# A change to a kernel

A Trainium2 kernel in raw Bass. Each change is traced through the code before it is run; then its result is given, and at the end why.

## The inputs

From the reference program:

~~~python
D_MODEL = 2048
BATCH = 1
SEQ = 256
DEPTH = 2
CHUNK = 64
N_MEM = 256
N_BRANCH = 4
BRANCH_WIDTH = D_MODEL // 4
HEAD_DIM = 128
N_HEADS = BRANCH_WIDTH // HEAD_DIM
IDX_HEADS = 8
IDX_DIM = 64
TOPK_MAX = 256
Q_BLOCK = 128
ROPE_BASE = 10000.0
EPS = 1e-6
W = BRANCH_WIDTH
SPLIT_SIZES = (W, W, W, W, IDX_HEADS * IDX_DIM, IDX_DIM, IDX_HEADS,
               W, W, W, W,
               W, W, W, W,
               W, W,
               N_BRANCH * D_MODEL)
IN_WIDTH = sum(SPLIT_SIZES)
DEPTH_2 = 1
MLA_HEADS = 8
Q_LORA = 512
KV_LORA = 512
QK_NOPE = 128
QK_ROPE = 64
V_DIM = 128
ROPE_THETA = 10000.0
DIL_HEADS = 8
DIL_DIM = 128
DIL_PATTERNS = ((128, 1), (512, 4), (2048, 16))
DIL_BLOCK = 64
N_BRANCH_2 = 2
D_FF = -(-8 * D_MODEL // (3 * 256)) * 256
RMS_EPS = 1e-6
NEG_INF = -1e30
D_IN = Q_LORA + KV_LORA + QK_ROPE + 3 * DIL_HEADS * DIL_DIM + N_BRANCH_2 * D_MODEL
_drawn_inputs = setup_inputs
def setup_inputs(seed=0):
    out = dict(first_inputs(seed))
    for name, value in second_inputs(seed + 1).items():
        if name != "x":
            out[name + "_2"] = value
    return out
def setup_inputs(seed=0):
    import zlib
    import numpy as np
    out = dict(_drawn_inputs(seed))
    spreads = {}
    factors = {'qk_norm_g': 8.0,
     'ret_norm_g': 4.703,
     'hgrn_norm_g': 5.03,
     'g_mix_2': 4.705,
     'b_gate_2': 8.0,
     'g_cq_2': 8.0,
     'g_ckv_2': 8.0,
     'g_q_nope_2': 8.0,
     'g_q_rope_2': 8.0,
     'g_k_nope_2': 8.0,
     'g_k_rope_2': 8.0,
     'g_q_dil_2': 8.0,
     'g_k_dil_2': 8.0,
     'g_ffn_2': 8.0}
    for name, (base, spread) in spreads.items():
        noise = np.random.default_rng([zlib.crc32(name.encode()), seed]).standard_normal(out[name].shape)
        drawn = base * np.exp(spread * noise) if base else spread * noise
        out[name] = jnp.asarray(drawn.astype(out[name].dtype))
    for name, factor in factors.items():
        out[name] = (out[name] * factor).astype(out[name].dtype)
    return out
~~~

## The kernel

This version passes the check below. Parts that the changes do not touch are left out, as marked.

~~~python
from contextlib import ExitStack
import numpy as np
import concourse.bass as bass
from concourse import mybir
F32 = mybir.dt.float32
F32R = mybir.dt.float32r
U8 = mybir.dt.uint8
ALU = mybir.AluOpType
ACT = mybir.ActivationFunctionType
AX = mybir.AxisListType.X
P = 128
D = 2048
# ... lines 13 to 26 left out
RING = 4
WIDE_RING = 6
WIDE = 2 * NB
STEPS = KD // 2
N_FF = 5632 // NB
FF, FF_PLAIN = 3, 2
PANEL_EVENTS = (0, 1, FF)
# ... lines 34 to 48 left out
class Block:
# ... lines 50 to 58 left out
    def chunks(self):
        return sum(4 if s in self.seven else 2 for s in range(STEPS)) if self.kind == "panel" else self.kt // self.ck
# ... lines 61 to 63 left out
def stream():
    out = []
    for l in range(DEPTH):
        for i, n in enumerate(("mk", "mv")):
            out.append(Block((n, l), ("mem", l), i * NB, "y", 0, KD, "kv"))
    for l in range(DEPTH):
# ... lines 70 to 76 left out
        for br in BRANCHES:
            for n in range(4):
# ... lines 79 to 83 left out
                out.append(Block(("merge", l, br, n), ("branch", l, BRANCH_ROW[br]), n * NB, "y", SLOT[br], 4, "merge0" if br == BRANCHES[0] else "merge"))
        for n in range(4):
            out.append(Block(("out", l, n), ("out", l), n * NB, "y", 0, KD, "add"))
# ... lines 87 to 93 left out
    for br, half in (("d", 1), ("l", 0)):
        for n in range(4):
            out.append(Block(("gate", 2, br, n), ("in2",), G2 + half * D + n * NB, "x", 0, KD, "bias"))
            out.append(Block(("merge", 2, br, n), ("dil",) if br == "d" else ("mla",), n * NB, "y", SLOT[br], 8, "merge0" if br == "d" else "merge"))
    for n in range(4):
        out.append(Block(("out", 2, n), ("o2",), n * NB, "y", 0, KD, "add"))
    def gt(j):
        return [Block(("gt", j), ("gu",), j * NB, "x", 0, KD, "gt")]
    def up(j):
        return [Block(("up", j), ("gu",), (N_FF + j) * NB, "x", 0, KD, "up")]
    def pair(j):
        return [Block(("panel", FF, "f", j), ("gu",), j * NB, "x", 0, KD, "panel", WIDE)]
    def down(j):
        return [Block(("down", j, n), ("down", j), n * NB, "y", 4 * (j % 2), 4, "add") for n in range(4)]
    for j in range(FF_PLAIN):
        out += gt(j) + up(j)
    for j in range(FF_PLAIN, N_FF):
        out += down(j - 2) + pair(j)
    out += down(N_FF - 2) + down(N_FF - 1)
    at, g, uses = 0, 1, [0, 0]
    panels = {b.name for b in out if b.kind == "panel"}
    for b in out:
        b.first = at
        at += b.chunks
        b.wide = b.kind == "panel" or (b.name[0] == "down" and b.name[1] > 0) or (b.name[0] == "merge" and b.name[1] < DEPTH and ("panel", *b.name[1:3], b.name[3] // 2) in panels)
        b.before = tuple(uses)
# ... lines 120 to 126 left out
BLOCKS = stream()
N_CHUNKS = BLOCKS[-1].end
def in_units():
    units, loads = [], []
    for b, blk in enumerate(BLOCKS):
# ... lines 132 to 144 left out
UNITS, LOADS = in_units()
assert len(UNITS) == N_CHUNKS
SUMS = [(b, s) for b, what, s, _ in UNITS if what == "sums24"]
SUMS_N = {x: i for i, x in enumerate(SUMS)}
LOAD_SUMS = {(b, 2 * s + j): i for (b, s), i in SUMS_N.items() for j in range(2)}
SUMS_UNIT = {(b, s): c for c, (b, what, s, _) in enumerate(UNITS) if what == "sums24"}
PANELS = [b for b, blk in enumerate(BLOCKS) if blk.kind == "panel"]
PANEL_N = {b: i for i, b in enumerate(PANELS)}
FIRST_PANEL = {l: min(b for b in PANELS if BLOCKS[b].name[1] == l) for l in PANEL_EVENTS}
LAST_PANEL = {l: max(b for b in PANELS if BLOCKS[b].name[1] == l) for l in PANEL_EVENTS}
FORMS_DONE = {l: sum(len(SEVENS[m]) for m in PANEL_EVENTS[:i + 1]) for i, l in enumerate(PANEL_EVENTS)}
FF_PANEL = {b: i for i, b in enumerate(b for b in PANELS if BLOCKS[b].name[1] == FF)}
STEM_END = {b: SUMS_UNIT[b, BLOCKS[b].seven[-1]] for b in PANELS}
STEM_ENDS = {c: b for b, c in STEM_END.items()}
def in_slots(wide, width):
    slots, prev, count = [], [], []
    last = [-1] * WIDE_RING
    n = [0] * WIDE_RING
    for i, w in enumerate(wide):
        ring = WIDE_RING if w else RING
        k = min(range(0, ring, width), key=lambda x: last[x]) if i % width == 0 else slots[-1] + 1
        slots.append(k)
        prev.append(last[k])
        count.append(n[k])
        last[k] = i
        n[k] += 1
    return slots, prev, count
FIRST_WIDE = {l: BLOCKS[FIRST_PANEL[l]].first for l in PANEL_EVENTS}
U_SLOT, U_PREV, _n = in_slots([BLOCKS[b].wide and not any(c in range(n, n + RING) for n in FIRST_WIDE.values()) for c, (b, _w, _s, _r) in enumerate(UNITS)], 1)
R_SLOT, R_PREV, R_COUNT = in_slots([BLOCKS[b].wide for b, _s in LOADS], 2)
LOADED_AT = {}
for _c, (_b, _w, _s, _r) in enumerate(UNITS):
    if _w == "low":
        LOADED_AT[_c] = (_r - 1, _r)
    elif _w in ("plain", "row"):
        LOADED_AT[_c] = (_r,)
# ... lines 181 to 186 stand in the diff
ENDS = {b.end - 1: i for i, b in enumerate(BLOCKS)}
def end_of(*name):
    return BLOCKS[BLOCK[name]].end
def schedule():
    side = {}
    def at(c, *stage):
        side.setdefault(c, []).append(stage)
    def soft(c, br, l, h):
        at(c, "s_turn", br, l, h)
        at(c + (3 if br == "l" else 2), "s_qk", br, l, h)
        at(c + 6, "s_pt", br, l, h)
        at(c + 8, "s_pv", br, l, h)
        at(c + (11 if br in "dl" else 12), "tail", br, l, h)
    for n in range(4):
        at(16 + 4 * n, "x_sq", 0, n)
    for i in range(KD // CK):
        at(9 + 2 * i, "first_feed", i)
    for l in range(DEPTH):
        r = BLOCKS[BLOCK["a_qi", l]].first
# ... lines 206 to 241 left out
        e = end_of("merge", l, "b", 2)
        for i in range(8):
            at(e - 1 + i, "m_feed", l, i // 2, i % 2)
        for n in range(4):
            at(end_of("out", l, n) + 1, "x_sq", l + 1, n)
            for half in range(2):
                at(end_of("out", l, n) + 1 + half, "x_feed", l + 1, n, half)
    r = BLOCKS[BLOCK["qd0", 2]].first
# ... lines 250 to 263 left out
    for n in range(4):
        for half in range(2):
            at(end_of("merge", 2, "l", n) + 2 + half if n < 2 else end_of("merge", 2, "l", 3) + 2 * n - 4 + half, "m_feed", 2, n, half)
    for n in range(4):
        at(end_of("out", 2, n) + 1, "x_sq", 3, n)
        for half in range(2):
            at(end_of("out", 2, n) + 1 + half, "x_feed", 3, n, half)
    for j in range(N_FF):
        for half in range(2):
            at((end_of("up", j) + 2 if j < FF_PLAIN else end_of("panel", FF, "f", j) + 4) + half, "h_feed", j, half)
    for i in range(len(SEVENS[FF])):
        at(end_of("up", 0) + 4 + 6 * i, "forms", FF, i)
# ... lines 276 to 302 left out
MERGE_N = {b.name: i for i, b in enumerate(b for b in BLOCKS if b.kind == "merge")}
BIAS_N = {b.name: i for i, b in enumerate(b for b in BLOCKS if b.kind == "bias")}
SILU_N = {b.name: i for i, b in enumerate(b for b in BLOCKS if b.kind in ("silu", "bias", "gt"))}
def need(name, s):
# ... lines 307 to 309 left out
    if s == 0 and name[0] == "merge" and name[3] == 0:
# ... lines 311 to 319 left out
    if s == 0 and name[0] == "down" and name[2] == 0:
# ... lines 321 to 323 left out
for _l in range(DEPTH):
    for _n, _w in (("x_gain", 16), ("qk_gain", 4), ("ret_gain", 4), ("hg_gain", 4), ("lb", 4)):
        PAR[_n, _l] = (sum(w for _, w in PAR.values()), _w)
for _n, _w in (("mix", 16), ("ffn", 16), ("cq", 4), ("ckv", 4), ("h2", 4), ("g2", 2 * ROPE2)):
    PAR[_n] = (sum(w for _, w in PAR.values()), _w)
N_PAR = sum(w for _, w in PAR.values())
SEEN = P + T
TABLES = {"ret": H * SEEN, "seen": SEEN, "cos": TT * 64, "sin": TT * 64, "cos2": TT * 32, "sin2": TT * 32}
def constants():
# ... lines 333 to 354 left out
    count = sum(((dist % dil == 0) & (dist <= dil * (win // (2 * dil)))).astype(np.float64) for win, dil in ((128, 1), (512, 4), (2048, 16)))
# ... lines 356 to 358 left out
def hybrid_program(nc, x, mem_by_col, w_in, w_mem_kv, w_branch, w_out, w_in2, b_gate, w_uq, w_ukv, w_o_mla, w_o_dil, w_o2, w_gu, w_down,
                   pars_d, x_by_col, k_ident, k_levels, k_tables, k_dil, x_kept, mkv_kept, out):
    with ExitStack() as ctx:
# ... lines 362 to 370 left out
        def sem(name):
            return ctx.enter_context(nc.semaphore(name))
# ... lines 373 to 393 left out
        tables = sb("tables", [P, sum(TABLES.values())])
# ... lines 395 to 399 left out
        for n, width in TABLES.items():
            a = sum(TABLES[m] for m in list(TABLES)[:list(TABLES).index(n)])
# ... lines 402 to 481 left out
            for _ in range(n // 2 - 1):
                next(places)
            return stat[:, a:a + n]
        ssq, rs, half = columns(16), columns(16), columns(16)
        o_ssq, o_rs = [columns(2) for _ in range(2)], [columns(2) for _ in range(2)]
        x_ssq, x_rs = [columns(8) for _ in range(4)], [columns(2) for _ in range(4)]
        l_ssq, l_rs = [columns(2) for _ in range(2)], [columns(2) for _ in range(2)]
        mx, nmx, esum, r_e = ([columns(2) for _ in range(2)] for _ in range(4))
        top8 = [columns(8) for _ in range(2)]
        wis = columns(16).rearrange("p (t h) -> p t h", t=TT)
        lb, oml = [columns(4) for _ in range(2)], [columns(4) for _ in range(2)]
        lt, le = [columns(4) for _ in range(2)], [columns(4) for _ in range(2)]
        x_gain = [par("x_gain", 0), par("x_gain", 1), par("mix"), par("ffn")]
        G = [psum(f"G{i}", [P, TT, NB]) for i in range(2)]
        X = psum("X", [P, 4, 512])
        PT = [X[:, i, :] for i in range(2)]
        PS, PO = X[:, 2, :], X[:, 3, :]
        raw_landed = [sem(f"raw_landed{i}") for i in range(WIDE_RING)]
# ... lines 500 to 505 stand in the diff
        ps_full, ps_free, po_full = sem("ps_full"), sem("ps_free"), sem("po_full")
        merge_done, sig_done = sem("merge_done"), sem("sig_done")
        x_sq_done, x_rs_done, l_sq_done, l_rs_done = (sem(n) for n in ("x_sq_done", "x_rs_done", "l_sq_done", "l_rs_done"))
        heads_squared, heads_summed, heads_normed = sem("heads_squared"), sem("heads_summed"), sem("heads_normed")
        max_done, exp_done = sem("max_done"), sem("exp_done")
        o_squared, o_scaled, y_ready = sem("o_squared"), sem("o_scaled"), sem("y_ready")
        gates_ready, ks_ready, qp_ready, acc_ready = sem("gates_ready"), sem("ks_ready"), sem("qp_ready"), sem("acc_ready")
        idx_ready, rel_full, rel_used = sem("idx_ready"), sem("rel_full"), sem("rel_used")
        roped, rope2_ready, decayed = sem("roped"), sem("rope2_ready"), sem("decayed")
        ident_in, pars_in, tables_in, levels_in, dil_in = (sem(n) for n in ("ident_in", "pars_in", "tables_in", "levels_in", "dil_in"))
        mem_in, x_in = [sem(f"mem_in{i}") for i in range(KD // CK)], [sem(f"x_in{i}") for i in range(4)]
        x_t_in = [sem(f"x_t_in{i}") for i in range(KD // CK)]
        mem_hi, mem_fed, first_hi, first_fed = sem("mem_hi"), sem("mem_fed"), sem("first_hi"), sem("first_fed")
        x_saved, x_back, mkv_out, mkv_in, bias_in, bias2_in, all_out = (sem(n) for n in ("x_saved", "x_back", "mkv_out", "mkv_in", "bias_in", "bias2_in", "all_out"))
        lb_shifted, lb_exp = sem("lb_shifted"), sem("lb_exp")
        act_chain, dve_chain, pool_chain = sem("act_chain"), sem("dve_chain"), sem("pool_chain")
        def cut(w, ck=CK):
            return w.rearrange("(c j p) n -> c p j n", j=ck, p=P)
        def slot_of(ring, more, k):
            return more[:, k - RING, :] if k >= RING else ring[:, k].rearrange("p j n -> p (j n)")
        def high_of(c):
            return slot_of(w_hi, hi_more, U_SLOT[c])
        def low_of(c):
            return slot_of(w_lo, lo_more, U_SLOT[c])
# ... lines 530 to 533 left out
        def source_of(c):
            b, what, s, r = UNITS[c]
            if what in ("sums13", "sums24"):
                i = 0 if what == "sums13" else 2
                return sums[:, SUMS_N[b, s] % 2, i:i + 2, :].rearrange("p f n -> p (f n)")
            return slot_of(raw, raw_more, R_SLOT[r])[:, 0:size_of(c)]
        def size_of(c):
            b, what, _s, _r = UNITS[c]
            return NB if what == "first" else WIDE if what != "plain" else BLOCKS[b].ck * BLOCKS[b].width
# ... lines 543 to 550 left out
        for j in range(N_FF):
            weights["down", j] = w_down[0, j * NB:(j + 1) * NB]
        rows = lambda a: a.rearrange("(t p) n -> p t n", p=P)
        def freed(eng, b):
            blk = BLOCKS[b]
# ... lines 556 to 564 left out
        def dst_of(b):
            name = BLOCKS[b].name
            return {"mk": mk, "mv": mv}.get(name[0]) if name[0] in ("mk", "mv") and name[1] == 0 else \
                {"mk": u["m_q"], "mv": u["m_z"]}.get(name[0]) if name[0] in ("mk", "mv") else u[name[0]]
        def columns_of(b):
            n = BLOCKS[b].col // NB
            return slice(n * NB, (n + 1) * NB)
        def event_of(b):
            name = BLOCKS[b].name
            return 3 if name[0] in ("gt", "up") else name[1]
        def ks_buf(l):
            return ks[max(l - 1, 0) % 2]
        def qp_buf(l):
            return qp[(l - 1) % 2] if l else q_c
        def hd(z, h, w=P):
            return lambda t: z[:, t, h * w:h * w + P]
        def soft_operands(br, h):
            if br == "a":
                return hd(u["a_q"], h), hd(u["a_k"], h), hd(u["a_v"], h)
            if br == "m":
                return hd(u["m_q"], h), hd(mk, h), hd(mv, h)
            if br == "d":
                return hd(qd, h), hd(kd, h), hd(vd, h)
            return hd(q2, h), hd(kv2, h, 256), lambda t: kv2[:, t, h * 256 + P:(h + 1) * 256]
        SOFT_SCALE = {"a": HD ** -0.5, "m": HD ** -0.5, "d": 1.0, "l": QW ** -0.5}
        block = ctx.enter_context(nc.Block())
        @block.sync
        def _(sp):
            def load(r):
# ... lines 594 to 600 stand in the diff
                    if r == first:
                        sp.wait_ge(y_ready, Y_OF[("s_pv", "l", 2, HEADS2 - 1) if l == FF else ("s_pv", "m", l, H - 1)] + 1)
                k = R_SLOT[r]
                if b in FF_PANEL:
                    pair = weights[blk.weights].rearrange("(c p) (h n) -> c p h n", p=P, h=2)
                    to = slot_of(raw, raw_more, k).rearrange("p (h n) -> p h n", h=2)
                    sp.dma_start(to, pair[s, :, :, blk.col:blk.col + NB]).then_inc(raw_landed[k], 16)
                    return
                to = slot_of(raw, raw_more, k)[:, 0:blk.ck * blk.width].rearrange("p (j n) -> p j n", n=blk.width)
                sp.dma_start(to, cut(weights[blk.weights], blk.ck)[s, :, :, blk.col:blk.col + blk.width]).then_inc(raw_landed[k], 16)
            def mem_load(i):
                sp.dma_start(mem_t[:, CK * i:CK * (i + 1), :], cut(mem_by_col)[i]).then_inc(mem_in[i], 16)
            def x_t_load(i):
                sp.dma_start(x_t[:, CK * i:CK * (i + 1), :], cut(x_by_col)[i]).then_inc(x_t_in[i], 16)
            def ident_load():
                sp.dma_start(ident[:], k_ident).then_inc(ident_in, 16)
            def x_load(n):
                sp.dma_start(xs[:, :, n * NB:(n + 1) * NB], rows(x[0])[:, :, n * NB:(n + 1) * NB]).then_inc(x_in[n], 16)
            def save(l, n):
# ... lines 620 to 626 stand in the diff
            def keep_mkv():
                for n in ("mk", "mv"):
                    freed(sp, BLOCK[n, 1])
                sp.dma_start(mkv_kept.rearrange("i (t p) n -> p (i t) n", p=P),
# ... lines 631 to 637 stand in the diff
                sp.wait_ge(y_ready, Y_OF["norm", "b", 1, H - 1] + 1)
                sp.dma_start(ret_tab[:, 0:1024], k_dil).then_inc(dil_in, 16)
            def bring_bias2():
                sp.wait_ge(y_ready, Y_OF["s_pv", "d", 2, HEADS2 - 1] + 1)
                sp.dma_start(bias_row2, b_gate[:, 0:D].partition_broadcast(P).rearrange("p l n -> p (l n)")).then_inc(bias2_in, 16)
            def back2():
                sp.wait_ge(y_ready, Y_OF["s_pv", "l", 2, HEADS2 - 1] + 1)
                sp.wait_ge(x_saved, 64 * DEPTH)
                sp.dma_start(xs2, rows(x_kept)).then_inc(x_back, 16)
            def first_tables():
                sp.dma_start(pars[:], pars_d).then_inc(pars_in, 16)
            def more_tables():
                sp.dma_start(tables[:], k_tables).then_inc(tables_in, 16)
                sp.dma_start(levels[:].rearrange("p l q -> p (l q)"), k_levels).then_inc(levels_in, 16)
            def bias_load():
                sp.wait_ge(mm_done, end_of("merge", DEPTH - 1, "b", 3))
                sp.dma_start(bias_row[:], b_gate[:, D:2 * D].partition_broadcast(P).rearrange("p l n -> p (l n)")).then_inc(bias_in, 16)
            r0, r1, r2 = (BLOCKS[BLOCK[n]].first for n in (("a_qi", 0), ("a_qi", 1), ("qd0", 2)))
            late = {}
            for n in range(4):
                late.setdefault(14 + 2 * n, []).append((x_load, n))
                for l in range(DEPTH):
                    late.setdefault(end_of("out", l, n) + 8, []).append((save, l, n))
# ... lines 661 to 668 left out
            for l, r in ((0, r0), (1, r1)):
                late.setdefault(end_of("merge", l, "b", 3), []).append((back, l))
# ... lines 671 to 680 left out
            for n in range(4):
                freed(sp, BLOCK["down", N_FF - 1, n])
                sp.dma_start(rows(out[0])[:, :, n * NB:(n + 1) * NB], xs2[:, :, n * NB:(n + 1) * NB]).then_inc(all_out, 16)
            sp.wait_ge(all_out, 64)
        @block.tensor
        def _(pe):
# ... lines 687 to 699 left out
            def m_feed(i, l, n, part):
                if l < DEPTH:
                    pe.wait_ge(x_banks_free, 2 * PANEL_N[LAST_PANEL[l]] + 2)
                pe.wait_ge(merge_done, MERGE_N["merge", l, "l" if l == 2 else "b", n] + 1)
# ... lines 704 to 717 left out
            def back(i, name, l):
                b = BLOCK[name, l]
                w = BLOCKS[b].width
# ... lines 721 to 735 left out
            def index(s, l, p):
# ... lines 737 to 741 left out
                for t in range(TT):
                    for j, out_j in enumerate((PS, PO)):
# ... lines 744 to 827 left out
            def b_turn(i, l, h):
                pe.wait_ge(roped, l + 1)
                turn(i, [(hd(u[z], h)(t), (2 * y + t) * P) for y, z in enumerate(("b_q", "b_k")) for t in range(TT)])
# ... lines 831 to 884 left out
            def three(bank, of_h, of_l, c, n, start, stop):
                cols = slice(n * NB, (n + 1) * NB)
                M.matmul(bank, of_h, high_of(c)[:, cols], start=start, stop=False)
                M.matmul(bank, of_h, low_of(c)[:, cols], start=False, stop=False)
# ... lines 889 to 891 left out
            def by_form(l, s, f):
                i = SEVENS[l].index(s)
                return form_hi[l][:, i, f, :], form_lo[:, i, f, :]
            def panel(b, blk):
                l, n = blk.name[1], PANEL_N[b]
                if n:
                    pe.wait_ge(x_banks_free, 2 * n)
                if l == FF:
                    turned(pe, PT_OF["h_feed", blk.name[3] - 1, 1])
                if b == FIRST_PANEL[l]:
                    if l == FF:
                        pe.wait_ge(ps_free, PS_OF["s_qk", "l", 2, HEADS2 - 1] + 1)
                        pe.wait_ge(y_ready, Y_OF["s_pv", "l", 2, HEADS2 - 1] + 1)
                    else:
                        turned(pe, PT_OF["tail", "b", l, H - 1])
                        pe.wait_ge(ps_free, PS_OF["b_qk", l, H - 1] + 1)
                        pe.wait_ge(y_ready, Y_OF["norm", "b", l, H - 1] + 1)
                    pe.wait_ge(forms_done, FORMS_DONE[l])
# ... lines 910 to 916 stand in the diff
                    elif what == "first":
                        if first:
                            pe.wait_ge(gm_free[0], blk.before[0])
                        mm = three(G[0][:, 0, :], *by_token(2 * s, 0), c, 0, first, last)
                    elif what == "sums13":
                        three(G[0][:, 1, :], *by_form(l, s, 0), c, 0, first, last)
                        if first:
                            pe.wait_ge(gm_free[1], blk.before[1])
                        mm = three(G[1][:, 0, :], *by_form(l, s, 2), c, 1, first, last)
                    elif what == "sums24":
                        three(G[1][:, 1, :], *by_form(l, s, 1), c, 0, first, last)
                        mm = three(PS, *by_token(2 * s + 1, 1), c, 1, False, False)
                    else:
                        end = s == KD - 1
                        for t, banks in enumerate(((PT[0], PT[1]), (PS, PO))):
                            for h, bank in enumerate(banks):
                                mm = three(bank, *by_token(s, t), c, h, c == blk.first, end)
                    mm.then_inc(mm_done, 1)
                    between(c)
            for b, blk in enumerate(BLOCKS):
                if blk.kind == "panel":
                    panel(b, blk)
                    continue
                ah, al = (xh, xl) if blk.pair == "x" else (yh, yl)
                if blk.before[blk.g]:
                    pe.wait_ge(gm_free[blk.g], blk.before[blk.g])
                for s in range(blk.chunks):
                    c = blk.first + s
                    fed = need(blk.name, s)
                    if fed:
                        turned(pe, PT_OF[fed])
                    if blk.name == ("mk", 0):
                        pe.wait_ge(mem_fed, s + 1)
# ... lines 950 to 956 stand in the diff
                            for q, (a, w) in enumerate(((ah, high_of), (ah, low_of), (al, high_of))):
                                mm = M.matmul(G[blk.g][0:blk.width, 0, 0:T], ringed(w, blk, c)[:, j, :], a[:, blk.kk + k, :],
                                              start=(k == 0 and q == 0), stop=(k == blk.kt - 1 and q == 2))
                            continue
                        for t in range(TT):
                            tok = slice(t * P, (t + 1) * P)
                            for q, (a, w) in enumerate(((ah, high_of), (ah, low_of), (al, high_of))):
                                mm = M.matmul(G[blk.g][:, t, :], a[:, blk.kk + k, tok], ringed(w, blk, c)[:, j, :],
                                              start=(k == 0 and q == 0), stop=(k == blk.kt - 1 and q == 2))
                    mm.then_inc(mm_done, 1)
                    between(c)
        @block.scalar
        def _(act):
            A = nc.scalar.activation
            def split(c):
                b, what, s, r = UNITS[c]
                if r is None:
                    act.wait_ge(sums_done, 2 * SUMS_N[b, s] + (1 if what == "sums13" else 2))
                else:
                    act.wait_ge(raw_landed[R_SLOT[r]], 16 * (R_COUNT[r] + 1))
                if U_PREV[c] >= 0:
                    act.wait_ge(mm_done, U_PREV[c] + 1)
                for l in PANEL_EVENTS:
                    if c in EXT_FIRST[l]:
                        if l == FF:
                            act.wait_ge(y_ready, Y_OF["s_pv", "l", 2, HEADS2 - 1] + 1)
                            act.wait_ge(x_sq_done, 16)
                        else:
# ... lines 985 to 990 stand in the diff
                if b == FIRST_PANEL[l]:
                    freed(act, BLOCK["gt", FF_PLAIN - 1] if l == FF else b - 1)
                    act.wait_ge(forms_done, FORMS_DONE[l])
                elif l == FF:
                    act.wait_ge(hidden_ready, FF_PANEL[b])
                else:
                    act.wait_ge(merge_done, MERGE_N[BLOCKS[b - 1].name] + 1)
                A(sig_wide[:, 0, 0:NB], G[0][:, 0, :], ACT.Copy)
                A(five, G[0][:, 1, :], ACT.Copy).then_inc(gm_free[0], 1)
                A(sig_wide[:, 1, 0:NB], G[1][:, 0, :], ACT.Copy)
                A(six, G[1][:, 1, :], ACT.Copy).then_inc(gm_free[1], 1)
            def wide_sigmoid(b):
                by = scale_of(b)
                act.wait_ge(x_banks_free, 2 * PANEL_N[b] + 2)
                if b in FF_PANEL:
                    for t in range(TT):
                        last = A(hidden[:, t, :], sig_wide[:, t, 0:NB], ACT.Sigmoid, scale=by[:, t:t + 1])
                    last.then_inc(wide_sig, 1)
                    return
                for t in range(TT):
                    last = A(sig_wide[:, t, :], sig_wide[:, t, :], ACT.Sigmoid, scale=by[:, t:t + 1])
                last.then_inc(wide_sig, 1)
            def scale_of(b):
                name = BLOCKS[b].name
# ... lines 1015 to 1023 left out
            def read_out(b):
                blk = BLOCKS[b]
# ... lines 1026 to 1028 left out
                if blk.kind == "kv":
                    act.wait_ge(mm_done, blk.end)
                    A(dst_of(b), g, ACT.Copy).then_inc(gm_free[blk.g], 1)
                elif blk.kind == "turned":
                    act.wait_ge(mm_done, blk.end)
                    A(turned_out[0:blk.width, :], G[blk.g][0:blk.width, 0, 0:T], ACT.Copy).then_inc(gm_free[blk.g], 1)
                elif blk.kind == "copy":
# ... lines 1036 to 1041 left out
                    for t in range(TT):
                        last = A(dst[:, t, :], g[:, t, :], ACT.Copy, scale=by[:, t:t + 1])
                    last.then_inc(gm_free[blk.g], 1)
                elif blk.kind == "silu":
                    act.wait_ge(mm_done, blk.end)
                    by, dst = scale_of(b), dst_of(b)
                    for t in range(TT):
                        last = A(dst[:, t, :], g[:, t, :], ACT.Sigmoid, scale=by[:, t:t + 1])
                    last.then_inc(sig_done, 1)
                elif blk.kind == "gt":
# ... lines 1052 to 1056 left out
                    else:
                        act.wait_ge(merge_done, MERGE_N["merge", 2, "l", 3] + 1)
                    for t in range(TT):
                        last = A(sig[:, t, :], g[:, t, :], ACT.Sigmoid, scale=by[:, t:t + 1])
                    last.then_inc(sig_done, 1)
                elif blk.kind == "sigmoid":
# ... lines 1063 to 1065 left out
                    if br == BRANCHES[0]:
                        if n:
                            freed(act, b - 1)
                        elif l:
                            act.wait_ge(merge_done, MERGE_N["merge", l - 1, "b", 3] + 1)
                    elif br == BRANCHES[1] and n == 0:
                        freed(act, b - 1)
                    else:
                        act.wait_ge(merge_done, MERGE_N[BLOCKS[b - 1].name] + 1)
                    for t in range(TT):
                        last = A(sig[:, t, :], g[:, t, :], ACT.Sigmoid, scale=by[:, t:t + 1])
                    last.then_inc(gm_free[blk.g], 1)
                elif blk.kind == "bias":
                    freed(act, b)
                    A(sig[:], sig[:], ACT.Sigmoid).then_inc(sig_done, 1)
            def high(i, pieces):
                act.wait_ge(pt_full, i + 1)
                for dst, a, z, gain in pieces:
                    last = A(dst, PT[i % 2][:, a:z], ACT.Copy, scale=1.0 if gain is None else gain)
# ... lines 1085 to 1090 left out
            def copied(i, pieces):
                act.wait_ge(pt_full, i + 1)
                for dst, n, a, z, gain in pieces:
                    last = A(dst, PT[i % 2][0:n, a:z], ACT.Copy, scale=1.0 if gain is None else gain)
# ... lines 1095 to 1098 left out
            def back(i, name, l):
                b = BLOCK[name, l]
                w, by, dst = BLOCKS[b].width, scale_of(b), dst_of(b)
                act.wait_ge(pt_full, i + 1)
                for t in range(TT):
                    if name == "a_kw":
                        twice = PT[i % 2][:, t * w:t * w + IDX_DIM].unsqueeze(1).broadcast_to([P, 2, IDX_DIM])
                        A(ki_twice[:, t, :].rearrange("p (j n) -> p j n", j=2), twice, ACT.Copy, scale=by[:, t:t + 1])
                        last = A(dst[:, t, IDX_DIM:], PT[i % 2][:, t * w + IDX_DIM:(t + 1) * w], ACT.Copy, scale=by[:, t:t + 1])
                    else:
                        last = A(dst[:, t, :], PT[i % 2][:, t * w:(t + 1) * w], ACT.Copy, scale=by[:, t:t + 1])
                last.then_inc(pt_free[i % 2], 1)
            def mem_high(i):
                act.wait_ge(mem_in[i], 16)
                A(yh[:, CK * i:CK * (i + 1), :], mem_t[:, CK * i:CK * (i + 1), :], ACT.Copy).then_inc(mem_hi, 1)
            def first_high(i):
                act.wait_ge(x_t_in[i], 16)
                act.wait_ge(pars_in, 16)
                for k in range(CK * i, CK * (i + 1)):
                    last = A(xh[:, k, :], x_t[:, k, :], ACT.Copy, scale=x_gain[0][:, k:k + 1])
                last.then_inc(first_hi, 1)
            def x_sq(e, n):
# ... lines 1121 to 1126 left out
                for t in range(TT):
                    last = A(sq_dump[t], res[e][:, t, n * NB:(n + 1) * NB], ACT.Square, accum_out=x_ssq[e][:, 2 * n + t:2 * n + t + 1])
                last.then_inc(x_sq_done, 1)
            def l_sq(j):
# ... lines 1131 to 1133 left out
                for t in range(TT):
                    last = A(lat_dump[t], (cqn, ckvn)[j][:, t, :], ACT.Square, accum_out=l_ssq[j][:, t:t + 1])
# ... lines 1136 to 1146 left out
            def s_qk(e, br, l, h):
                act.wait_ge(max_done, e + 1)
                for t in range(TT):
                    z = PS[:, t * T:(t + 1) * T] if br in "ml" else sc_a[:, KEYS[t]] if br == "a" else sc[:, t, :]
                    last = A(pr_a[:, KEYS[t]] if br == "a" else pr[:, t, :], z, ACT.Exp, bias=nmx[e % 2][:, t:t + 1], scale=SOFT_SCALE[br], accum_out=esum[e % 2][:, t:t + 1])
                last.then_inc(exp_done, 1)
            def output_squares(o, n):
# ... lines 1154 to 1156 left out
                for t in range(TT):
                    last = A(sq_dump[t][:, 0:P], PO[:, t * P:(t + 1) * P], ACT.Square, accum_out=o_ssq[n % 2][:, t:t + 1])
                last.then_inc(o_squared, 1)
            def between(c):
                for stage in SIDE.get(c, ()):
# ... lines 1162 to 1185 left out
                    elif what == "rel":
# ... lines 1187 to 1190 left out
                        A(rel[0][:, 0:SEEN], PS[:, 0:SEEN], ACT.Relu)
                        A(rel[1][:, 0:SEEN], PO[:, 0:SEEN], ACT.Relu).then_inc(ps_free, 1)
# ... lines 1193 to 1196 left out
                    elif what == "c_f":
                        i = PT_OF[stage]
                        act.wait_ge(pt_full, i + 1)
                        A(f2, PT[i % 2][:], ACT.Sigmoid).then_inc(pt_free[i % 2], 1)
# ... lines 1201 to 1210 left out
                    elif what == "forms":
                        l, i = args
                        act.wait_ge(forms_ready, FORM_N[stage] + 1)
                        A(form_hi[l][:, i], form[FORM_N[stage] % 2], ACT.Copy).then_inc(form_rounded, 1)
            for c in range(N_CHUNKS):
# ... lines 1216 to 1218 left out
                if c == 10:
                    act.wait_ge(pars_in, 16)
                    act.wait_ge(lb_shifted, 1)
                    for l in range(DEPTH):
                        last = A(le[l], par("lb", l), ACT.Exp)
                    last.then_inc(lb_exp, 1)
                for e in BEHIND[c]:
                    ended = ENDS.get(e)
                    later = ended is not None and BLOCKS[ended].kind == "bias"
                    if ended is not None and not later:
                        read_out(ended)
                    if e in STEM_ENDS:
                        stem(STEM_ENDS[e])
                    if e - 1 in ENDS and BLOCKS[ENDS[e - 1]].kind == "panel":
                        wide_sigmoid(ENDS[e - 1])
                    between(e)
                    if later:
                        read_out(ended)
        @block.vector
        def _(dve):
            V = nc.vector
            links = [0]
            def link(ins):
                ins.then_inc(dve_chain, 1)
                links[0] += 1
                dve.wait_ge(dve_chain, links[0])
            def sums13(n, r):
# ... lines 1246 to 1252 stand in the diff
                q, to = pair_of(r), sums[:, n % 2]
                dve.wait_ge(sums_done, 2 * n + 1)
                link(V.tensor_tensor(to[:, 2, :], q[:, 1, 1, :], to[:, 0, :], ALU.subtract))
# ... lines 1256 to 1261 stand in the diff
                    sums24(SUMS_N[b, s], r)
                dve.wait_ge(hi_done, c + 1)
                if U_PREV[c] >= 0:
                    dve.wait_ge(mm_done, U_PREV[c] + 1)
                n = size_of(c)
                V.tensor_tensor(low_of(c)[:, 0:n], source_of(c), high_of(c)[:, 0:n].bitcast(F32), ALU.subtract).then_inc(lo_done, 1)
            def cross(b):
                freed(dve, b)
                link(V.tensor_tensor(six, sig_wide[:, 0, 0:NB], six, ALU.add))
                V.tensor_tensor(sig_wide[:, 0, NB:], six, five, ALU.add)
                link(V.tensor_tensor(sig_wide[:, 1, 0:NB], six, sig_wide[:, 1, 0:NB], ALU.add))
                V.tensor_tensor(sig_wide[:, 1, NB:], sig_wide[:, 1, 0:NB], five, ALU.add).then_inc(crossed, 1)
            def gather(b):
                pn = PANEL_N[b]
                dve.wait_ge(mm_done, BLOCKS[b].end)
                dve.wait_ge(crossed, pn + 1)
                for t in range(TT):
                    both = X[:, 2 * t:2 * t + 2, :].rearrange("p a n -> p (a n)")
                    V.tensor_tensor(sig_wide[:, t, :], both, sig_wide[:, t, :], ALU.add).then_inc(x_banks_free, 1)
# ... lines 1281 to 1290 left out
            def scaled_product(b, dst, by, other):
                blk = BLOCKS[b]
# ... lines 1293 to 1296 left out
            def read_out(b):
                blk = BLOCKS[b]
# ... lines 1299 to 1312 left out
                elif blk.kind == "add":
# ... lines 1314 to 1319 left out
                    V.tensor_tensor(dst, g, dst, ALU.add).then_inc(gm_free[blk.g], 1)
                elif blk.kind == "bias":
# ... lines 1322 to 1329 left out
                    for t in range(TT):
                        last = V.scalar_tensor_tensor(out=sig[:, t, :], in0=g[:, t, :], scalar=x_rs[2][:, t:t + 1], in1=row, op0=ALU.mult, op1=ALU.add)
                    last.then_inc(gm_free[blk.g], 1)
                elif blk.kind in ("merge0", "merge"):
# ... lines 1334 to 1339 left out
                    elif blk.name[1] == 2:
                        dve.wait_ge(sig_done, SILU_N[BLOCKS[b - 1].name] + 1)
# ... lines 1342 to 1346 left out
                    else:
                        V.tensor_tensor(by, g, by, ALU.mult).then_inc(gm_free[blk.g], 1)
                        freed(dve, b)
                        V.tensor_tensor(dst, by, dst, ALU.add).then_inc(merge_done, 1)
# ... lines 1351 to 1392 left out
            def s_qk(s, e, br, l, h):
                dve.wait_ge(ps_full, s + 1)
                flat = core[:, 512:1024]
                if br == "d":
                    dve.wait_ge(dil_in, 16)
                    link(V.scalar_tensor_tensor(out=flat, in0=PS[:], scalar=HD ** -0.5, in1=ret_tab[:, 512:1024], op0=ALU.mult, op1=ALU.add))
                    V.scalar_tensor_tensor(out=flat, in0=ret_tab[:, 0:512], scalar=2.0 ** -(h + 1), in1=flat, op0=ALU.mult, op1=ALU.add).then_inc(ps_free, 1)
                    dve.wait_ge(ps_free, s + 1)
                    src = sc
                elif br == "a":
                    V.tensor_tensor(sc_a, PS[:, 0:SEEN], score, ALU.add).then_inc(ps_free, 1)
# ... lines 1404 to 1437 left out
            def c_f(i, l, g):
                turned(dve, i)
                for j in range(2):
                    h = 2 * g + j
                    last = V.tensor_scalar(f2[:, j * T:(j + 1) * T], f2[:, j * T:(j + 1) * T], oml[l][:, h:h + 1], lb[l][:, h:h + 1], ALU.mult, ALU.add)
# ... lines 1443 to 1481 left out
            def index(n, l, p):
# ... lines 1483 to 1488 left out
                for j in range(2):
                    for t in range(TT):
                        ins = V.scalar_tensor_tensor(out=score[:, KEYS[t]], in0=rel[j][:, KEYS[t]], scalar=wis[:, t, 2 * p + j:2 * p + j + 1],
                                                     in1=score[:, KEYS[t]], op0=ALU.mult, op1=ALU.add)
# ... lines 1493 to 1543 left out
            def lower_bounds():
# ... lines 1545 to 1550 left out
                link(V.tensor_tensor(lt[0], le[0], le[1], ALU.add))
# ... lines 1552 to 1555 left out
                link(V.tensor_tensor(lt[0], le[0], le[1], ALU.add))
                link(V.tensor_tensor(lb[1], lt[0], le[0], ALU.subtract))
                for l in range(DEPTH):
                    link(V.tensor_scalar(oml[l], lb[l], -1.0, 1.0, ALU.mult, ALU.add))
# ... lines 1560 to 1574 left out
        def _(pool):
# ... lines 1576 to 1581 left out
            def root(dst, src, count, n):
                link(V.tensor_scalar(src, src, 1.0 / count, EPS, ALU.mult, ALU.add))
                return V.tensor_tensor(dst, src, half[:, 0:n], ALU.pow)
            def x_norm(e):
                pool.wait_ge(x_sq_done, 4 * (e + 1))
                s = x_ssq[e]
                link(V.tensor_tensor(s[:, 0:4], s[:, 0:4], s[:, 4:8], ALU.add))
                link(V.tensor_tensor(s[:, 0:2], s[:, 0:2], s[:, 2:4], ALU.add))
# ... lines 1590 to 1612 left out
            def branch_c(l, g):
                pool.wait_ge(gates_ready, CF_OF["c_f", l, g] + 1)
                V.tensor_scalar(ks[0], f2, -1.0, 1.0, ALU.mult, ALU.add).then_inc(ks_ready, 1)
# ... lines 1616 to 1626 left out
            def x_forms(l, i):
# ... lines 1628 to 1632 left out
                link(V.tensor_tensor(whole, xh[:, k:k + 2, :].bitcast(F32), xl[:, k:k + 2, :].bitcast(F32), ALU.add))
                a11, a21, a12, a22 = (whole[:, j, t * P:(t + 1) * P] for j in range(2) for t in range(TT))
                f = form[n % 2]
                link(V.tensor_tensor(f[:, 0, :], a21, a22, ALU.add))
# ... lines 1637 to 1639 left out
            def rotate(z, heads, n, c_s):
# ... lines 1641 to 1648 left out
                return V.tensor_tensor(x2, x2, d, ALU.add)
# ... lines 1650 to 1685 left out
            for q in range(2):
                for k, (j, f) in enumerate(((0, 0), (1, 1), (0, 1), (1, 0))):
# ... lines 1688 to 1699 left out
            q_r = q_rope.rearrange("p t (h n) -> p t h n", n=ROPE2)
            k_h = kv2.rearrange("p t (h n) -> p t h n", n=2 * P)
            kr_h = krn.rearrange("p t (h n) -> p t h n", h=1)
            brought(pool, "kr", 2)
            head_norm("kr", 2, kr_h, 1, ROPE2)
            for i in range(3):
                freed(pool, BLOCK[f"uq{i}", 2])
            head_norm("qr", 2, q_r, HEADS2, ROPE2)
            tab = lambda q: tuple(rope2_tab[:, q, k] for k in range(4))
            link(rotate(kr_h, 1, 32, tab(1)))
            rotate(q_r, HEADS2, 32, tab(0)).then_inc(rope2_ready, 1)
            for i in range(2):
                head_norm(f"q{i}", 2, q_nope[:, :, 4 * i:4 * i + 4, :], 4)
                for j in range(2):
                    freed(pool, BLOCK[f"ukv{2 * i + j}", 2])
                head_norm(f"k{i}", 2, k_h[:, :, 4 * i:4 * i + 4, 0:P], 4)
            x_norm(3)
            turned(pool, PT_OF["x_feed", FF, 3, 1])
# ... lines 1718 to 1723 stand in the diff
        cols += [inputs["norm_g"][l].reshape(16, P).T, inputs["qk_norm_g"][l].T, inputs["ret_norm_g"][l].T, inputs["hgrn_norm_g"][l].T, inputs["lb_logits"][l].T]
    cols += [inputs["g_mix_2"][0].reshape(16, P).T, inputs["g_ffn_2"][0].reshape(16, P).T, inputs["g_cq_2"][0].reshape(4, P).T, inputs["g_ckv_2"][0].reshape(4, P).T]
    cols += [inputs[n][0].reshape(P, 1) for n in ("g_q_nope_2", "g_k_nope_2", "g_q_dil_2", "g_k_dil_2")]
    cols += [np.broadcast_to(inputs[n][0], (P, ROPE2)) for n in ("g_q_rope_2", "g_k_rope_2")]
    return np.ascontiguousarray(np.concatenate(cols, 1))
INPUTS = ['x', 'mem', 'w_in', 'w_mem_kv', 'w_branch', 'w_out', 'w_in_2', 'b_gate_2', 'w_uq_2', 'w_ukv_2',
          'w_o_mla_2', 'w_o_dil_2', 'w_o_2', 'w_gate_up_2', 'w_down_2']
def kernel(**inputs):
    import concourse.bacc as bacc
    from concourse.bass_utils import run_bass_kernel_spmd
    nc = bacc.Bacc("TRN2", target_bir_lowering=False, num_devices=1, dynamic_dma_scratch_size=1024)
    arrays = {f"in_{name}": np.ascontiguousarray(inputs[name]) for name in INPUTS}
    arrays["in_mem"] = np.ascontiguousarray(np.asarray(inputs["mem"])[0].T)
    by_head = np.asarray(inputs["w_uq_2"])[0].reshape(NB, HEADS2, QW)
    arrays["in_w_uq_2"] = np.concatenate([by_head[None, :, :, :NOPE].reshape(1, NB, -1), by_head[None, :, :, NOPE:].reshape(1, NB, -1)], 2)
    arrays["in_pars"] = packed({name: np.asarray(a) for name, a in inputs.items()})
    arrays["in_x_by_col"] = np.ascontiguousarray(np.asarray(inputs["x"])[0].T)
    arrays |= {f"const_{name}": a for name, a in constants().items()}
# ... lines 1742 to 1748 left out
~~~

## The check

Each version is built for the chip and then run in the instruction-level simulator with its race detector on. The run must end, and the outputs must be finite and agree with the reference within bounds. A version can fail by a data race, a semaphore race, a deadlock, NaN or inf, wrong values, a read of memory that it has not written, or a refusal by the build. The simulator fills memory that was never written with NaN and refuses most reads of bytes that still belong to an earlier tile.

## Change 1, to the kernel above

~~~diff
--- before.py
+++ after.py
@@ -181,6 +181,10 @@
 SPLIT_OF = {r: c for c, (_b, _w, _s, r) in enumerate(UNITS) if r is not None}
 R_BEHIND = [max(U_PREV[:c + 1]) for c in range(N_CHUNKS)] + [N_CHUNKS]
 BEHIND = {c: range(max(R_BEHIND[c], 0), R_BEHIND[c + 1]) for c in range(N_CHUNKS)}
+ADDED = [c for c, (b, _w, s, _r) in enumerate(UNITS) if BLOCKS[b].name[0] == "down" and BLOCKS[b].name[1] < N_FF - 2 and s == 1]
+ADDED_N = {c: i for i, c in enumerate(ADDED)}
+def lows(n):
+    return n - sum(1 for c in ADDED if c < n)
 EXT_FIRST = {l: [min(c for c in range(FIRST_WIDE[l], N_CHUNKS) if U_SLOT[c] == k) for k in (4, 5)] for l in PANEL_EVENTS}
 EXT_LOAD = {l: min(r for r, (b, _s) in enumerate(LOADS) if b >= FIRST_PANEL[l] and R_SLOT[r] >= RING) for l in PANEL_EVENTS}
 BLOCK = {b.name: i for i, b in enumerate(BLOCKS)}
@@ -500,6 +504,7 @@
         sums_done, forms_ready, forms_done, form_rounded = sem("sums_done"), sem("forms_ready"), sem("forms_done"), sem("form_rounded")
         crossed, x_banks_free, wide_sig, hidden_ready = sem("crossed"), sem("x_banks_free"), sem("wide_sig"), sem("hidden_ready")
         hi_done, lo_done, mm_done = sem("hi_done"), sem("lo_done"), sem("mm_done")
+        lo_negative, lo_added = sem("lo_negative"), sem("lo_added")
         gm_free = [sem(f"gm_free{i}") for i in range(2)]
         pt_full, pt_hi = sem("pt_full"), sem("pt_hi")
         pt_free = [sem(f"pt_free{i}") for i in range(2)]
@@ -594,7 +599,10 @@
                 b, s = LOADS[r]
                 blk = BLOCKS[b]
                 if R_PREV[r] >= 0:
-                    sp.wait_ge(lo_done, SPLIT_OF[R_PREV[r]] + 1)
+                    if SPLIT_OF[R_PREV[r]] in ADDED_N:
+                        sp.wait_ge(lo_added, 16 * (ADDED_N[SPLIT_OF[R_PREV[r]]] + 1))
+                    else:
+                        sp.wait_ge(lo_done, lows(SPLIT_OF[R_PREV[r]] + 1))
                     if LOADS[R_PREV[r]] in LOAD_SUMS:
                         sp.wait_ge(sums_done, 2 * LOAD_SUMS[LOADS[R_PREV[r]]] + 2)
                 for l, first in EXT_LOAD.items():
@@ -620,7 +628,7 @@
                 freed(sp, BLOCK["out", l, n])
                 sp.dma_start(rows(x_kept)[:, :, n * NB:(n + 1) * NB], xs[:, :, n * NB:(n + 1) * NB]).then_inc(x_saved, 16)
             def back(l):
-                sp.wait_ge(lo_done, STEM_END[LAST_PANEL[l]] + 1)
+                sp.wait_ge(lo_done, lows(STEM_END[LAST_PANEL[l]] + 1))
                 if l:
                     sp.wait_ge(x_saved, 64 * l)
                 sp.dma_start(xs, rows(x[0] if l == 0 else x_kept)).then_inc(x_back, 16)
@@ -631,7 +639,7 @@
                              arena[:, 9360:11408].rearrange("p (i n) -> p i n", n=NB)).then_inc(mkv_out, 16)
             def bring_mkv():
                 sp.wait_ge(mkv_out, 16)
-                sp.wait_ge(lo_done, end_of("merge", 0, "b", 3))
+                sp.wait_ge(lo_done, lows(end_of("merge", 0, "b", 3)))
                 sp.dma_start(arena[:, 11408:13456].rearrange("p (i n) -> p i n", n=NB),
                              mkv_kept.rearrange("i (t p) n -> p (i t) n", p=P)).then_inc(mkv_in, 16)
             def bring_dil():
@@ -910,7 +918,7 @@
                 for c in range(blk.first, blk.end):
                     _b, what, s, _r = UNITS[c]
                     first, last = s == blk.seven[0], s == blk.seven[-1]
-                    pe.wait_ge(lo_done, c + 1)
+                    pe.wait_ge(lo_done, lows(c + 1))
                     if what == "low":
                         three(PT[0], *by_token(2 * s + 1, 0), c, 0, False, False)
                         mm = three(PT[1], *by_form(l, s, 3), c, 1, False, False)
@@ -950,7 +958,10 @@
                     if blk.name == ("a_qi", 0):
                         pe.wait_ge(first_fed, s + 1)
                         pe.wait_ge(ident_in, 16)
-                    pe.wait_ge(lo_done, c + 1)
+                    if c in ADDED_N:
+                        pe.wait_ge(lo_added, 16 * (ADDED_N[c] + 1))
+                    else:
+                        pe.wait_ge(lo_done, lows(c + 1))
                     for j in range(blk.ck):
                         k = s * blk.ck + j
                         if blk.kind == "turned":
@@ -985,6 +996,8 @@
                             act.wait_ge(y_ready, Y_OF["norm", "b", l, H - 1] + 1)
                             act.wait_ge(o_squared, NORM_OF["norm", "b", l, H - 1] + 1)
                 A(high_of(c)[:, 0:size_of(c)], source_of(c), ACT.Copy).then_inc(hi_done, 1)
+                if c in ADDED_N:
+                    A(low_of(c)[:, 0:size_of(c)], source_of(c), ACT.Copy, scale=-1.0).then_inc(lo_negative, 1)
             def stem(b):
                 _, l, br, m = BLOCKS[b].name
                 act.wait_ge(mm_done, STEM_END[b] + 1)
@@ -1246,7 +1259,7 @@
                 for k in (r, r + 1):
                     dve.wait_ge(raw_landed[R_SLOT[k]], 16 * (R_COUNT[k] + 1))
                 if n >= 2:
-                    dve.wait_ge(lo_done, SUMS_UNIT[SUMS[n - 2]] + 1)
+                    dve.wait_ge(lo_done, lows(SUMS_UNIT[SUMS[n - 2]] + 1))
                 q = pair_of(r)
                 V.tensor_tensor(sums[:, n % 2, 0:2, :], q[:, :, 1, :], q[:, 0, :, :], ALU.subtract).then_inc(sums_done, 1)
             def sums24(n, r):
@@ -1256,6 +1269,8 @@
                 V.tensor_tensor(to[:, 3, :], q[:, 1, 0, :], to[:, 2, :], ALU.subtract).then_inc(sums_done, 1)
             def split(c):
                 b, what, s, r = UNITS[c]
+                if c in ADDED_N:
+                    return
                 if what == "low":
                     sums13(SUMS_N[b, s], r - 1)
                 elif what == "first":
@@ -1718,6 +1733,9 @@
             pool.wait_ge(y_ready, Y_OF["s_pv", "l", 2, HEADS2 - 1] + 1)
             for i in range(len(SEVENS[FF])):
                 x_forms(FF, i)
+            for i, c in enumerate(ADDED):
+                pool.wait_ge(lo_negative, i + 1)
+                V.dma_start(low_of(c).bitcast(F32), source_of(c), accum_op=ALU.add).then_inc(lo_added, 16)
 def packed(inputs):
     cols = []
     for l in range(DEPTH):
~~~

### Trace

1. Hunks in order.
 - `ADDED`, `ADDED_N`, `lows(n)`: lists the unit of each `down` block with `s == 1` and j below `N_FF - 2`; `lows` removes those units from a `lo_done` count.
 - Two new semaphores, `lo_negative` and `lo_added`.
 - SP `load`: reuse of a raw slot waits `lo_added` or the reduced `lo_done`.
 - SP `back` and `bring_mkv`: reduced `lo_done` counts.
 - PE `panel`: reduced count. PE plain blocks: `lo_added` at `16 * (ADDED_N[c] + 1)` for an added unit.
 - ACT `split`: for an added unit, a second copy with scale -1 into `low_of(c)`, incrementing `lo_negative`.
 - DVE `sums13`: reduced count. DVE `split`: returns early for added units.
 - Pool tail: after `x_forms`, one accumulating DMA per added unit from `source_of(c)` into `low_of(c)`, adding 16 to `lo_added`.

2. Which units are added, in numbers? `D_FF` is 5632 and `NB` is 512 (`col // NB` over 2048 columns in four blocks), so `N_FF = 11`. The j range is 0 to 8, n is 0 to 3: 36 units. A `down` block has kt 4. Its slot holds `WIDE` = 1024 elements and the `merge` rows with kt 4 use the same plain form, so with two panels per chunk there are two chunks, s = 0 and s = 1. Inside one `down(j)` the added units are at first+1, +3, +5, +7, two apart.

3. Does `lows` count correctly? `lo_done` rises once per unit except added ones, in unit order. For an unadded c, its ordinal is `c + 1` minus the added units below c + 1. `lows(c + 1)` subtracts c' < c + 1, which is the same set. First trip: no added unit lies below, so `lows(c + 1) = c + 1`. Just after the first added unit a, unit a + 1 needs a + 2 - 1 = a + 1, and DVE has made exactly that many. At the end the total is `N_CHUNKS` - 36. `sums13` names a `sums24` unit, never an added one, so its wait is reachable. `back(l)` and `bring_mkv` point at units before any FF unit, so nothing changes in value. The count holds.

4. Is the arithmetic right? ACT writes `low_of(c)` as -raw in the same format as `high_of(c)`; if that rounds as the high copy does, the result is -high. The DMA then adds raw, giving raw - high, which is what the DVE subtraction wrote. `low_of(c).bitcast(F32)` makes destination and source both float32, so the transfer does not cast. The Trainium skill's DMA page ties per-element accumulate to SWDGE, that is GpSimd, and this transfer stands in the `pool` function. The binding of `V` there is in lines left out; elsewhere in that function it issues `ALU.pow` ops. Shapes: the slot row is 1024 wide and `size_of(c)` is 1024 for ck 2, width 512. Whether the builder objects to a float32 DMA feeding a float32r operand is not shown.

5. Does the ACT write of `low_of(c)` collide with the slot's former reader? `split` in ACT first does `act.wait_ge(mm_done, U_PREV[c] + 1)`, so the matmul that read the slot has ended. The former low writer, DVE or DMA, ended before that matmul. The accumulating DMA is issued after `lo_negative >= i + 1`, attached to the ACT copy itself, so -high has landed. Raw reuse waits for `lo_added`. These data edges exist, provided the `lo_added` waits mean what they say.

6. Can the pool tail come too late and lock the machine? Let E be the end of `up` 0. `gt(1)` and `up(1)` take 8 chunks each, `down(0)` starts at E+16, the first added unit is E+17, and the first FF panel begins at E+24. `forms` stages sit at E+4, E+10, E+16, E+22 and so on. The first panel already waits `FORMS_DONE[FF]` in the passing code, so the stages must lie about within E+24, hence at most four forms. `form[n % 2]` is double buffered, so Pool's fourth form should need only the second rounding at E+10, before E+17. The exact waits in `x_forms` are left out. No cycle shows in the printed lines.

7. Do ACT, Pool and PE form a cycle at an added unit? PE at c waits for DMA i, Pool waits for ACT's copy of c, ACT waits `U_PREV[c]`, an earlier matmul. All edges go back in unit order, so none closes.

8. What meets a wait on `lo_added`? Pool's loop is `pool.wait_ge(lo_negative, i + 1)`, then `V.dma_start(...).then_inc(lo_added, 16)`. Nothing in it waits for DMA i before DMA i + 1 is issued. Question: does some other edge hold DMA i + 1 back until DMA i has landed? DMA i + 1 needs ACT's copy for c + 2. That copy needs:
 - its raw slot landed;
 - `mm_done >= U_PREV[c + 2] + 1`.

9. Run for `down(0)`, whose `wide` flag is false (`name[1] > 0` fails), so U slots are picked from four. Away from ring changes, `U_PREV[c + 2]` is c - 2. ACT needs the matmul of c - 2 done, not that of c. PE's matmul for c, the only printed consumer of DMA i besides the raw reload, comes later. For j ≥ 1 six slots are used: `U_PREV[c + 2]` is about c - 4, looser still, so even c + 4 needs only about c - 2.

10. Does the raw side order it? The raw load for c + 2 waits for the split of the load previously in its slot. With rings of four or six filled in pairs, that is four or six loads back, before c. ACT's behind work covers units below `U_PREV` of the next unit, also before c. So neither path contains the completion of DMA i.

11. Consequence, with i = 0 and i = 1 in flight: PE waits `lo_added >= 16` for the first unit, and both DMAs are adding to that semaphore. The skill's DMA page states that each of 16 engines posts its own +1 independently, that two DMAs in flight on one semaphore can satisfy the first wait before the first has fully landed, and that one semaphore per in-flight slot is needed. Being on the same Pool queue does not make the first 16 increments those of the first DMA. The wait for 16, and the SP wait in `load`, can be met by different increments. Contrast `raw_landed[k]`, `mem_in[i]` and `x_in[n]`, each separate, and `all_out`, where only the total 64 is waited for.

12. Weighing. Counts, shapes, slot reuse and engine order close. The unordered increments on `lo_added` are structural, present from the first pair of added units. They would also leave PE reading `low_of(c)` while its DMA may still write, but that follows from the semaphore fault. A builder objection to the float32 DMA write or to the small DMA scratch is possible but unsupported by printed lines. The forecast is a semaphore race on `lo_added`.

Verdict before the run: it fails with a semaphore race (chance of passing: 10 in 100).

### Result

The version failed with a semaphore race.

~~~text
SemaphoreRace: Pool (I-31820) increments semaphore 118:lo_added from 16 to 32 and is not ordered after SP (I-2002)'s wait for it >= 16, which can be met by Pool (I-31818) (incremented it to 16) and also by this update: on hardware the wait may pass after either.
~~~

## Trying a fix

Step 11 found this fault. I-31818 and I-31820 are Pool's first two accumulating DMAs, raising `lo_added` to 16 and 32; I-2002 is SP's wait for 16 in `load`. Pool must wait for each full count before issuing the next DMA, which covers the SP and PE waits together.

~~~diff
--- before.py
+++ after.py
@@ -1737,4 +1737,5 @@
                 pool.wait_ge(lo_negative, i + 1)
                 V.dma_start(low_of(c).bitcast(F32), source_of(c), accum_op=ALU.add).then_inc(lo_added, 16)
+                pool.wait_ge(lo_added, 16 * (i + 1))
 def packed(inputs):
     cols = []
~~~

Each update from `16 * (i + 1)` upward now follows every increment counted by the SP and PE waits for that value, so neither can pass early. The new wait depends only on a DMA already issued, so it adds no cycle, and Pool ends at 16 * 36 = 576. A wrong value from the accumulated low part, or another ordering fault hidden by the first stop, remains possible; passing is more likely. Chance of passing: 84 in 100.

The patched version passed the check.

The pass confirms that a full-count wait after each accumulating DMA removes the race in the simulator; the patched version was not run on a chip. It cures the fault, but gives up overlap between these DMAs. "Pool must wait for each full count" is too strong: separate semaphores for the in-flight slots could also separate the counts. The wait after the 36th DMA orders no later one. No other printed place needs the same mend.

## Why change 1 failed

The rule comes from the Trainium skill's DMA page: each of 16 engines posts its own +1, so with two DMAs in flight on one semaphore a count below their total does not show that the first has landed. Before the change, DVE's in-order `lo_done` increments protected these lines. A chip could be harmed too: that page reports stale data, seen in one test program; here that would mean an unfinished `low_of(c)` for PE or an overwritten raw slot.

The trace in hindsight. Steps 8 to 11 decided it, and they hold. The recounts agree: 36 added units, E+17 for the first, `U_PREV` of c + 2 equal to c - 2 in a ring of four. Step 11 named both the PE and SP waits; the message names SP's. Its remedy of one semaphore per in-flight slot is one cure; the patched version keeps one semaphore and has one accumulating DMA in flight at a time. The failing run got past the build, so step 12's builder doubt is closed. The patched version's pass settles, in the simulator and within the check's bounds, the arithmetic of step 4 and the deadlock questions of steps 6 and 7. Step 6 rested on left-out waits in `x_forms`, and step 4 on a binding of `V` and a rounding not printed.

To carry over. When several DMAs count on one semaphore, as when they replace an engine's op, look at each wait for less than the total: check whether a later DMA can be issued before the counted increments have all arrived and without being ordered after that wait. If so, wait for the full count before issuing the next, or give each in-flight slot its own semaphore.
